# Two-layer hybrid block: latent attention, differential attention, gated recurrence, gated MLP

A Trainium2 kernel in Tile, and a series of changes to it. Each change is traced through the code, then its result is given.

The kernel keeps activations feature-major, eight tiles of 128 features by up to 512 tokens, and runs two layers; the last layer forms queries for 256 tokens only. In each layer, low-rank projections feed sixteen latent-attention heads, eight differential heads and a gated recurrence follow, and the merged branches pass an output projection, a norm and a gated MLP. Every large product is three TensorE matmuls over a high part and a residual (`mm3`), accumulated in PSUM tiles of tags `mm`, `po`, `tr` and `sc`; ScalarE does table functions and copies, VectorE the arithmetic, and the sync queue loads and spills. Projections are Python generators, and `fill` takes steps from `queue` to interleave their instructions with attention. Semaphores come from tracked reads and writes of each tile, and tag slots bound how far work runs ahead.

## The inputs

The reference program's inputs, by name, type and shape:

~~~text
x: float32 [1, 256, 1024]
c: float32 [1, 1024]
ctx: float32 [1, 256, 1024]
c_ctx: float32 [1024]
w_mod: float32 [2, 1024, 6144]
b_mod: float32 [2, 6144]
norm1_g: float32 [2, 1024]
norm2_g: float32 [2, 1024]
w_in: float32 [2, 1024, 8864]
conv_w: float32 [2, 4, 1024]
conv_b: float32 [2, 1024]
lru_wa: float32 [2, 2, 8, 128, 128]
lru_ba: float32 [2, 2, 1024]
lru_wi: float32 [2, 2, 8, 128, 128]
lru_bi: float32 [2, 2, 1024]
lru_lambda: float32 [2, 2, 1024]
mla_qn_g: float32 [2, 384]
mla_w_uq: float32 [2, 384, 1536]
mla_kvn_g: float32 [2, 256]
mla_w_ukv: float32 [2, 256, 2048]
mla_q_g: float32 [2, 96]
mla_k_g: float32 [2, 96]
diff_q_g: float32 [2, 64]
diff_k_g: float32 [2, 64]
diff_lambda: float32 [2, 4, 64]
diff_subln_g: float32 [2, 128]
w_br_a: float32 [2, 1024, 1024]
w_br_b: float32 [2, 1024, 1024]
w_br_c: float32 [2, 1024, 1024]
w_out: float32 [2, 1024, 1024]
w_ffn_in: float32 [2, 1024, 5632]
w_ffn_out: float32 [2, 2816, 1024]
~~~

## The kernel

This version passes the check below. Parts that the changes do not touch are left out, as marked.

~~~python
import math
from collections import deque
from contextlib import ExitStack
import concourse.bass as bass
import concourse.tile as tile
from concourse import mybir
from concourse.masks import make_identity
from concourse._compat import with_exitstack
F32 = mybir.dt.float32
F32R = mybir.dt.float32r
I32 = mybir.dt.int32
AF = mybir.ActivationFunctionType
ALU = mybir.AluOpType
AX = mybir.AxisListType
PSUM = bass.MemoryType.PSUM
P = 128
D = 1024
KT = 8
SEQ = 256
CTX = 256
T = SEQ + CTX
LAYERS = 2
HID = 2816
FT = HID // P
GRID_W = 64
EPS = 1e-6
N1, N2, CW, CB, BA, BI, LA, QN, KVN, SUB, GQ, GK, BM = 0, 8, 16, 48, 56, 72, 88, 104, 107, 109, 110, 111, 112
NPRM = 160
RQ, RK, RDQ, RDK = 0, 32, 64, 128
NROW = 192
W_RX, W_RG, W_MG, W_DQ, W_DK, W_DV, W_BA, W_BB, W_BC, W_OUT, W_G, W_U = 0, 4, 8, 20, 24, 28, 32, 36, 40, 44, 48, 59
NPAIR = 70
WB = 3
PAR = dict(pre=5000, mla=2000, dsc=3000, dit=3000, pace0=0.6, pace1=0.34, rx=0.7, rg=0.7, off=0, wpri=100, na0=(), na1=())
@with_exitstack
def tile_hybrid(ctx: ExitStack, tc: tile.TileContext, xt, cvec, prm, row, dlam, rope, wmod, wfm, wcq, wckv, wuq, wukv, wlru, wfo, out):
    nc = tc.nc
    V = nc.vector
    A = nc.scalar
    G = nc.gpsimd
    const = ctx.enter_context(tc.tile_pool(name="const", bufs=1))
    lay = ctx.enter_context(tc.tile_pool(name="lay", bufs=1))
    sm = ctx.enter_context(tc.tile_pool(name="sm", bufs=4))
    big = ctx.enter_context(tc.tile_pool(name="big", bufs=5))
    wp = ctx.enter_context(tc.tile_pool(name="wp", bufs=WB))
    dram = ctx.enter_context(tc.tile_pool(name="dram", bufs=1, space=bass.MemoryType.DRAM))
    x = big.tile([P, KT, T], F32, tag="big", name="x0")
    for t in range(0, KT, 2):
        nc.sync.dma_start(x[:, t:t + 2, :], xt[:, t:t + 2, :])
    cv = const.tile([P, KT, 2], F32, name="cv")
    nc.sync.dma_start(cv, cvec)
    prmt, modt = [], []
    for l in range(LAYERS):
        pt_ = const.tile([P, NPRM], F32, name=f"prm{l}")
        nc.sync.dma_start(pt_, prm[l])
        prmt.append(pt_)
        modt.append(const.tile([P, 6, 2, KT], F32, name=f"mod{l}"))
    ident = const.tile([P, P], F32, name="ident")
    make_identity(nc, ident)
    ones = const.tile([P, P], F32, name="ones")
    V.memset(ones, 1.0)
    eps1 = const.tile([P, 1], F32, name="eps1")
    V.memset(eps1, EPS)
    def f(ap):
        return ap.bitcast(F32)
    def split(dH, dL, src, scale=None):
        if scale is None:
            A.activation(dH, src, AF.Copy)
            V.tensor_tensor(out=dL, in0=src, in1=f(dH), op=ALU.subtract)
        else:
            A.activation(dH, src, AF.Copy, scale=scale)
            V.scalar_tensor_tensor(out=dL, in0=src, scalar=scale, in1=f(dH), op0=ALU.mult, op1=ALU.subtract)
    ready = deque()
    ring = {"st": 0, "w": 0}
    more = {"st": [], "w": []}
    def stage():
        ring["st"] = (ring["st"] + 1) % (WB + len(more["st"]))
        if ring["st"] < WB:
            return wp.tile([P, 1024], F32, tag="st", name="st")
        return more["st"][ring["st"] - WB]
    def wload(src, n=1024):
# ... lines 82 to 88 left out
        if ring["w"] < WB:
            H = wp.tile([P, 1024], F32R, tag="wh", name="wh")
            L = wp.tile([P, 1024], F32R, tag="wl", name="wl")
        else:
            H, L = more["w"][ring["w"] - WB]
# ... lines 94 to 101 left out
    def ahead(srcs):
        ready.extend([(str(src), *wload(src, n)) for src, n in srcs])
# ... lines 104 to 112 left out
    def mm3(ps, wH, wL, xH, xL, start, stop, skip=False):
        nc.tensor.matmul(ps, wH, xH, start=start, stop=False, skip_group_check=skip)
        nc.tensor.matmul(ps, wH, xL, start=False, stop=False, skip_group_check=skip)
        nc.tensor.matmul(ps, wL, xH, start=False, stop=stop, skip_group_check=skip)
    def rsqrt(ss, scale, eps, n, name, add=None, soon=False):
        v = sm.tile([P, n], F32, tag="rqv", name=name + "v", bufs=2)
        t = sm.tile([P, n], F32, tag="rqt", name=name + "t", bufs=2)
        y = sm.tile([P, n], F32, tag="rqy", name=name, bufs=8)
# ... lines 121 to 138 left out
    def issue_after(b, a):
        tc.add_manual_dep(b.ins, a.ins.name, mybir.DependencyInfo(mybir.DependencyClass.NoSync, mybir.DependencyReason.DATA), reason="one table for all")
    queue = deque()
    credit = [0.0]
    def fill(ns):
        credit[0] += ns
        tc.cur_priority += PAR['off']
        while credit[0] > 0 and queue:
            try:
                credit[0] -= next(queue[0])
            except StopIteration:
                queue.popleft()
        tc.cur_priority -= PAR['off']
        if not queue:
            credit[0] = 0.0
    def flush():
        while queue:
            fill(1e6)
    def run(gen):
        for _ in gen:
            pass
    def mm_ns(n):
        return n / 2.4 + 2.5
    cth = const.tile([P, KT, 2], F32, name="cth")
    A.activation(cth, cv, AF.Tanh, scale=0.5)
    V.tensor_scalar(out=cv, in0=cv, scalar1=0.5, scalar2=None, op0=ALU.mult)
    cs = const.tile([P, KT, 32], F32, name="cs")
    V.memset(cs, 0.0)
    V.scalar_tensor_tensor(out=cs[:, :, 0:2], in0=cth, scalar=1.0, in1=cv, op0=ALU.add, op1=ALU.mult)
    def mod_vector(l, s, pst_, mst):
        ps = pst_("ps_mod")
        for k in range(KT):
            st = stage()
            nc.sync.dma_start(st, wmod[l, k * P:(k + 1) * P, s * D:(s + 1) * D])
            for g in range(4):
                nc.tensor.matmul(
                    ps[32 * g:32 * g + 32, 0:256], cs[:, k, :], st[:, g * 256:(g + 1) * 256],
                    start=(k == 0), stop=(k == KT - 1), tile_position=(0, 32 * g),
                )
            yield 440
        ms = mst()
        A.activation(ms[:, :256], ps[:, 0:256], AF.Copy)
        pst = pst_("pst")
        for j in range(2):
            nc.tensor.transpose(pst[:, j * P:(j + 1) * P], ms[:, j * P:(j + 1) * P], ident)
        m = modt[l]
        for v in range(2):
            for j in range(2):
                V.tensor_tensor(
                    out=m[:, s, v, :].rearrange("p (g j) -> p g j", j=2)[:, :, j],
                    in0=pst[:, j * P:(j + 1) * P].rearrange("p (g r) -> p g r", r=32)[:, :, v],
                    in1=prmt[l][:, BM + s * KT:BM + (s + 1) * KT].rearrange("p (g j) -> p g j", j=2)[:, :, j],
                    op=ALU.add,
                )
        yield 220
    def halves(TQ):
        return [(0, 0, SEQ)] + ([(1, SEQ, T)] if TQ == T else [])
    def norm_stats(TQ, ps, t_sq):
        held = {}
        def sq(x, t, n=1):
            s = t_sq()[:, :n * TQ]
            A.activation(s.rearrange("p (n c) -> p n c", n=n), x[:, t:t + n, :TQ], AF.Square)
            if n == 2:
                V.tensor_tensor(out=s[:, :TQ], in0=s[:, :TQ], in1=s[:, TQ:], op=ALU.add)
                held[t] = s[:, :TQ]
            else:
                held[t] = s
                if t % 2 == 1:
                    V.tensor_tensor(out=held[t - 1], in0=held[t - 1], in1=held.pop(t), op=ALU.add)
        def total(p):
            nc.tensor.matmul(ps[:, :TQ], ones, held.pop(2 * p), start=(p == 0), stop=(p == KT // 2 - 1))
        return sq, total
# ... lines 211 to 214 left out
    def norm_scale(x, t, TQ, rstd, u):
        V.tensor_tensor(out=u[:, :TQ], in0=x[:, t, :TQ], in1=rstd[:, :TQ], op=ALU.mult)
    def norm_gain(l, TQ, gcol, ssc):
        am = sm.tile([P, 2, KT], F32, tag="am", name="am", bufs=2)
# ... lines 219 to 225 left out
    def big_pair(name, TQ):
        if TQ == T:
            return [big.tile([P, KT, T], F32R, tag="big", name=name + c) for c in "HL"]
        b = big.tile([P, KT, 2, TQ], F32R, tag="big", name=name)
        return b[:, :, 0, :], b[:, :, 1, :]
    def fm_block(l, widx, i):
        return wfm[l, widx + i // 2, i % 2], 1024
    def gemm_fm(l, widx, npair, xH, xL, TQ, ps_, consume, k_first=False):
        one = 2 * TQ <= 512
        for p in range(npair):
            if one:
                ps = ps_("ps0").rearrange("p (j n) -> p j n", j=2)
                pss = [ps[:, j, :] for j in range(2)]
            else:
                pss = [ps_(f"ps{j}")[:, :TQ] for j in range(2)]
            for hf in range(2):
                H, L = wload(*fm_block(l, widx, 2 * p + hf))
                H = H.rearrange("p (k n) -> p k n", n=256)
                L = L.rearrange("p (k n) -> p k n", n=256)
                order = [(j, kk) for kk in range(4) for j in range(2)] if k_first and p == 0 else [(j, kk) for j in range(2) for kk in range(4)]
                for i, (j, kk) in enumerate(order):
                    k = hf * 4 + kk
                    mm3(pss[j], H[:, kk, j * P:(j + 1) * P], L[:, kk, j * P:(j + 1) * P], xH[:, k, :TQ], xL[:, k, :TQ],
                        k == 0 and not (one and j == 1), k == KT - 1 and not (one and j == 0), one)
                    if k == KT - 1:
                        if not one:
                            consume(2 * p + j, 1, pss[j].unsqueeze(1))
                        elif j == 1:
                            consume(2 * p, 2, ps)
                    if i % 4 == 3:
                        yield 12 * mm_ns(TQ)
    def gemm_tm(l, widx, xH, xL, toks, ps_, consume):
        pss = [ps_(f"pst{i}").rearrange("p (t n) -> p t n", t=2) for i in range(len(toks) // 2)]
        for hf in range(2):
            H, L = wload(wfm[l, widx, hf])
            H = H.rearrange("p (k n) -> p k n", n=256)
            L = L.rearrange("p (k n) -> p k n", n=256)
# ... lines 263 to 270 left out
    def layer_params(l, t_tmp):
        pm = prmt[l]
        lam_init = lam_inits[l]
        rw = lay.tile([P, NROW], F32, tag="rw", name="rw")
        nc.sync.dma_start(rw, row[l])
        def lt(shape, name):
            return lay.tile(shape, F32, tag=name, name=name)
# ... lines 278 to 316 left out
        sv = lt([P, 16], "sv")
        V.tensor_scalar(out=sv, in0=ey, scalar1=2.0, scalar2=None, op0=ALU.add)
        V.reciprocal(out=sv, in_=sv)
        V.tensor_tensor(out=sv, in0=sv, in1=ey, op=ALU.mult)
        s2 = lt([P, 16], "s2")
        V.tensor_tensor(out=s2, in0=sv, in1=sv, op=ALU.mult)
        po = lt([P, 16], "po")
        V.memset(po, 1.0 / 19)
        for n in range(17, 0, -2):
            V.tensor_tensor(out=po, in0=po, in1=s2, op=ALU.mult)
            V.tensor_scalar(out=po, in0=po, scalar1=1.0 / n, scalar2=None, op0=ALU.add)
        V.tensor_tensor(out=po, in0=po, in1=sv, op=ALU.mult)
        V.tensor_scalar(out=ax, in0=la, scalar1=-1.0, scalar2=0.0, op0=ALU.mult, op1=ALU.max)
        nsp = lt([P, 2, KT], "nsp")
        V.scalar_tensor_tensor(out=nsp.rearrange("p a b -> p (a b)"), in0=po, scalar=2.0, in1=ax, op0=ALU.mult, op1=ALU.add)
        V.tensor_scalar(out=nsp, in0=nsp, scalar1=-4.0, scalar2=None, op0=ALU.mult)
        hb = lt([P, 2, 2, KT], "hb")
        V.tensor_scalar(out=hb.rearrange("p a b c -> p (a b c)"), in0=pm[:, BA:BA + 32], scalar1=0.5, scalar2=None, op0=ALU.mult)
        return rw, tabs, gkk, gsub, nlam, nsp, hb
    xspill = dram.tile([P, KT, T], F32, name="xspill")
    yspill = dram.tile([P, KT, T], F32, name="yspill")
    for l in range(LAYERS):
        last = l == LAYERS - 1
        TQ = SEQ if last else T
        qtoks = [0, 1] if last else [0, 1, 2, 3]
        nq = len(qtoks)
        alltoks = [0, 1, 2, 3]
        pm, md = prmt[l], modt[l]
        with ExitStack() as c1:
            wk = c1.enter_context(tc.tile_pool(name=f"wk{l}", bufs=2, reuse_waits="tile"))
            pp = c1.enter_context(tc.tile_pool(name=f"pp{l}", bufs=1, space=PSUM, reuse_waits="tile"))
            def tmp(tag, bufs, shape=(P, 512), dt=F32, name=None):
                return wk.tile(list(shape), dt, tag=tag, name=name or tag, bufs=bufs)
            def t_tok(name):
                return tmp("tok", 8, (P, 384), name=name)
            def t_qk(name, dt=F32R):
                return tmp("qk", 6, dt=dt, name=name)
            def t_cq(name, dt=F32R):
                return tmp("cq", 10, dt=dt, name=name)
            def t_v(name, dt=F32R):
                return tmp("v", 6, dt=dt, name=name)
            def t_p(name):
                return tmp("p", 4, name=name)
            def t_pt(name, dt=F32R):
                return tmp("pt", 6, dt=dt, name=name)
            def t_sc():
                return tmp("sc", 2, name="scr")
            def ps_mm(name):
                return pp.tile([P, 512], F32, tag="mm", name=name, bufs=3)
            def ps_po(name):
                return pp.tile([P, 512], F32, tag="po", name=name, bufs=1)
            def ps_tr(name):
                return pp.tile([P, 512], F32, tag="tr", name=name, bufs=2)
            def ps_sc(name):
                return pp.tile([P, 512], F32, tag="sc", name=name, bufs=2)
            lr_first = [(wckv[l, c], 576) for c in range(3)]
            if l == 0:
                rw, tabs, gkk, gsub, nlam, nsp, hb = layer_params(0, t_sc)
                ps_n, rstd = ps_po("ps_norm"), t_v("rstd", F32)
                sq, total = norm_stats(T, ps_n, lambda: t_p("sq"))
                for t in range(KT):
                    sq(x, t)
                    if t % 2 == 1:
                        total(t // 2)
                for t in range(0, KT, 2):
                    nc.sync.dma_start(xspill[:, t:t + 2, :], x[:, t:t + 2, :])
                norm_rstd(T, ps_n, rstd)
                for t in range(KT):
                    norm_scale(x, t, T, rstd, x[:, t, :])
                run(mod_vector(0, 0, ps_mm, t_sc))
                run(mod_vector(0, 1, ps_mm, t_sc))
                ahead(lr_first)
                hH = big.tile([P, KT, T], F32R, tag="big", name="hH")
                hL = big.tile([P, KT, T], F32R, tag="big", name="hL")
# ... lines 391 to 393 left out
            if last:
                room = big.tile([P, 4, 1024], F32R, tag="big", name="room")
                more["w"] = [(room[:, 0, :], room[:, 1, :]), (room[:, 2, :], room[:, 3, :])]
            oH, oL = big_pair("o", TQ)
            acc = big.tile([P, KT, T], F32, tag="big", name="acc")
            if last:
                flat = acc.rearrange("p k t -> p (k t)")
                more["st"] = [flat[:, i * 1024:(i + 1) * 1024] for i in (2, 3)]
                acc = flat[:, :KT * TQ].rearrange("p (k t) -> p k t", k=KT)
            def rope_tm(dst, src, tb, tt, H, n):
                c = tb[:, 0, tt, :].unsqueeze(1).to_broadcast([P, H, n])
                V.tensor_tensor(out=dst, in0=src, in1=c, op=ALU.mult)
                t2 = tmp("rp", 1, (P, 256), name="rp")
                t2v = t2[:, :H * n].rearrange("p (h d) -> p h d", h=H)
                for e in range(2):
# ... lines 409 to 413 left out
                    )
                V.tensor_tensor(out=dst, in0=dst, in1=t2v, op=ALU.add)
            def softmax_raw(S, sc_ap, dst, total=None):
                st = sm.tile([P, 4], F32, tag="st4", name="st4", bufs=12)
                V.tensor_reduce(out=st[:, 0:1], in_=S, axis=AX.X, op=ALU.max, negate=True)
                V.tensor_tensor(out=st[:, 1:2], in0=st[:, 0:1], in1=sc_ap, op=ALU.mult)
                A.activation(dst, S, AF.Exp, scale=sc_ap, bias=st[:, 1:2], accum_out=st[:, 2:3] if total is None else total)
                if total is None:
                    V.reciprocal(out=st[:, 3:4], in_=st[:, 2:3])
                return st[:, 3:4]
# ... lines 424 to 451 left out
            def scores(qH, qL, kH, kL, tt, K):
                S = ps_sc("S")
# ... lines 454 to 457 left out
            krr = lay.tile([P, 4, 32], F32, tag="krr", name="krr")
            sskr = lay.tile([P, 4], F32, tag="sskr", name="sskr")
            def low_rank(wsrc, n, nf, toks, gcol, pss, extra, res):
                nf_c = nf * P
                for c in range(4):
                    H, L = wload(wsrc[l, c], 2 * n)
                    H = H[:, :2 * n].rearrange("p (k n) -> p k n", n=n)
                    L = L[:, :2 * n].rearrange("p (k n) -> p k n", n=n)
                    for tt in toks:
                        for kk in range(2):
                            k = 2 * c + kk
                            mm3(pss[tt][:, :n], hH[:, k, tt * P:(tt + 1) * P], hL[:, k, tt * P:(tt + 1) * P], H[:, kk, :], L[:, kk, :], k == 0, k == KT - 1)
                        yield 6 * mm_ns(n)
                nt = len(toks)
                ss = sm.tile([P, 4], F32, tag="lrss", name="lrss", bufs=2)
                us = {}
                for tt in toks:
                    scr = t_sc()
                    A.activation(scr[:, :nf_c], pss[tt][:, :nf_c], AF.Square, accum_out=ss[:, tt:tt + 1])
                    u = t_tok("lru")
                    A.activation(u[:, :n], pss[tt][:, :n], AF.Copy)
                    us[tt] = u
                rs = rsqrt(ss[:, :nt], 1.0 / nf_c, EPS, nt, "lrs")
                yield 1
                for tt in toks:
                    V.tensor_scalar(out=us[tt][:, :nf_c], in0=us[tt][:, :nf_c], scalar1=rs[:, tt:tt + 1], scalar2=None, op0=ALU.mult)
                    if extra is not None:
                        extra(tt, us[tt])
                for i in range(nf):
                    pt = ps_tr("lrt")
                    for tt in toks:
                        nc.tensor.transpose(pt[:, tt * P:(tt + 1) * P], us[tt][:, i * P:(i + 1) * P], ident)
                    rH, rL = t_cq("rH"), t_cq("rL")
                    split(rH[:, :nt * P], rL[:, :nt * P], pt[:, :nt * P], scale=pm[:, gcol + i:gcol + i + 1])
                    res.append((rH, rL))
                    yield 4 * 109
            def kr_part(tt, u):
                kr = u[:, 256:288]
                scr = t_sc()
# ... lines 497 to 502 left out
            def mla_uq(g):
                HA, LA_ = wload(wuq[l, g, :, 0:768], 768)
                HB, LB = wload(wuq[l, g, :, 768:1152], 384)
                wq = [(HA[:, 0:384], LA_[:, 0:384]), (HA[:, 384:768], LA_[:, 384:768]), (HB[:, :384], LB[:, :384])]
                ssq = sm.tile([P, 4, 4], F32, tag="ssq", name="ssq", bufs=2)
# ... lines 508 to 527 left out
            def mla_kv(pr):
                H, L = wload(wukv[l, pr // 2].rearrange("p (i n) -> p i n", i=2)[:, pr % 2, :], 512)
                H = H[:, :512].rearrange("p (k n) -> p k n", k=2)
                L = L[:, :512].rearrange("p (k n) -> p k n", k=2)
                vH, vL = t_v("vH"), t_v("vL")
                ssk = sm.tile([P, 4, 2], F32, tag="ssk", name="ssk", bufs=2)
                ks, kk = {}, []
                for i in range(2):
                    ps = ps_mm("pskv")
                    for tt in (2 * i, 2 * i + 1):
                        for k in range(2):
                            mm3(ps[:, (tt % 2) * 256:(tt % 2) * 256 + 256], ckvT[k][0][:, tt * P:(tt + 1) * P], ckvT[k][1][:, tt * P:(tt + 1) * P], H[:, k, :], L[:, k, :], k == 0, k == 1)
                    psv = ps.rearrange("p (t h c) -> p t h c", t=2, h=2)
                    scv = t_sc()[:, :256].rearrange("p (t h c) -> p t h c", t=2, h=2)
                    A.activation(scv, psv[:, :, :, 0:64], AF.Square)
                    kt_ = t_tok("kt")
                    kv_ = kt_.rearrange("p (t h d) -> p t h d", t=2, h=2)
                    A.activation(kv_[:, :, :, 0:64], psv[:, :, :, 0:64], AF.Copy)
                    dv_ = [w_[:, 2 * i * P:2 * (i + 1) * P].rearrange("p (t h c) -> p t h c", t=2, h=2) for w_ in (vH, vL)]
                    split(dv_[0], dv_[1], psv[:, :, :, 64:128])
# ... lines 548 to 559 left out
            def mla_prep(h):
                qs, ks = mq[h // 4][0], mk[h // 2]
                ptq = ps_tr("trq")
                for tt in qtoks:
                    nc.tensor.transpose(ptq[:96, tt * P:(tt + 1) * P], qs[tt].rearrange("p (h d) -> p h d", d=96)[:, h % 4, :], ident)
                qH, qL = t_qk("qH"), t_qk("qL")
                split(qH[:96, :TQ], qL[:96, :TQ], ptq[:96, :TQ])
                ptk = ps_tr("trk")
                for tt in range(4):
                    nc.tensor.transpose(ptk[:96, tt * P:(tt + 1) * P], ks[tt][:, h % 2, :], ident)
                kH, kL = t_qk("kH"), t_qk("kL")
                split(kH[:96, :], kL[:96, :], ptk[:96, :], scale=gkk[:96])
                mqk[h] = (qH, qL, kH, kL)
            def mla_sc(h):
                rq = mq[h // 4][1]
                pl, pc = [], []
                for tt in qtoks:
                    S = scores(*mqk[h], tt, slice(0, 96))
                    p_ = pc[0][1] if tt == 3 else t_p("pr")
                    dst = p_[:, :512] if tt < 2 else p_[:, (tt - 2) * 256:(tt - 1) * 256]
                    r = softmax_raw(S, rq[:, tt, h % 4:h % 4 + 1], dst)
                    if tt in PAR['na%d' % l]:
                        A.activation(dst, dst, AF.Copy, scale=r)
                    else:
                        V.tensor_scalar(out=dst, in0=dst, scalar1=r, scalar2=None, op0=ALU.mult)
                    if tt < 2:
                        pl.append(dst)
                    else:
                        pc.append((dst, p_))
                mpr[h] = (pl, [a for a, _ in pc])
            def mla_pt(h):
                mpt[h] = probs_T(*mpr.pop(h))
            def mla_pv(h):
                if h % 2:
                    mo[0] = ps_po("po")
                pv(mo[0], *mv[h // 2], mpt.pop(h), 0, P if h % 2 else 64)
                if h % 2 == 0:
                    split(oH[:, h // 2, :TQ], oL[:, h // 2, :TQ], mo[0][:, :TQ])
            def gate_acc(t, n, ps):
                A.activation(acc[:, t:t + n, :TQ], ps, AF.Tanh, scale=0.5)
            def proj_acc(t, n, ps):
                V.scalar_tensor_tensor(out=acc[:, t:t + n, :TQ], in0=acc[:, t:t + n, :TQ], scalar=1.0, in1=ps, op0=ALU.add, op1=ALU.mult)
            ckvT, cqT = [], []
            queue.append(gemm_fm(l, W_MG + 4, 4, hH, hL, TQ, ps_mm, gate_acc))
            gk = low_rank(wckv, 288, 2, alltoks, KVN, [ps_mm("lr"), ps_mm("lr"), ps_mm("lr"), ps_po("lr")], kr_part, ckvT)
            for _ in range(17):
                next(gk)
            gq = low_rank(wcq, 384, 3, qtoks, QN, [ps_sc("lr"), ps_sc("lr")] + ([] if last else [ps_tr("lr"), ps_tr("lr")]), None, cqT)
            for _ in range(4 * nq + 1):
                next(gq)
            run(gk)
            fill(PAR['pre'])
            g = mla_kv(0)
            next(g), next(g)
            run(gq)
            run(g)
            fill(PAR['pre'])
            run(mla_uq(0))
            fill(PAR['pre'])
            mla_prep(1)
            fill(PAR['pre'])
            for i in range(17):
                if i > 0:
# ... lines 623 to 625 left out
                if i < 15:
                    mla_prep(i + 1 ^ 1)
                if i % 2 == 0 and i < 14:
                    run(mla_kv(i // 2 + 1))
                if i % 4 == 2 and i < 14:
                    run(mla_uq(i // 4 + 1))
                fill(PAR['mla'])
                if i > 0:
                    mla_pv(i - 1 ^ 1)
            flush()
            dq_, dk_, drq, dvv, dqk, dpr, dpt, dsub, ds0 = {}, {}, {}, {}, {}, {}, {}, {}, {}
            def diff_proj(hp):
                def qk_tm(tt0, ps, ss, store, key, ro):
# ... lines 639 to 654 left out
                ssq = sm.tile([P, 4, 4], F32, tag="ssq", name="dssq", bufs=2)
                ssk = sm.tile([P, 4, 4], F32, tag="dssk", name="dssk", bufs=2)
# ... lines 657 to 670 left out
                yield from gemm_tm(l, W_DV + hp, hH, hL, alltoks, ps_mm, v_tm)
            def need(hp, d):
                while hp not in d:
                    credit[0] = 0.0
                    fill(1)
# ... lines 676 to 689 left out
            def diff_sc(h, ns):
                s0 = sm.tile([P, 4], F32, tag="s0", name="s0", bufs=4)
                ds0[h] = s0
                hp, hh = divmod(h, 2)
                qk = dqk.pop(h)
                rq = drq[hp]
                pl, pc = [], []
                for tt in qtoks:
                    p1 = pc[0][1] if tt == 3 else t_p("dp1")
                    sl = slice(0, 512) if tt < 2 else slice((tt - 2) * 256, (tt - 1) * 256)
                    p2 = t_p("dp2")
                    rr = []
                    for m, dst, total in ((0, p1[:, sl], s0[:, tt:tt + 1]), (1, p2[:, sl], None)):
                        S = scores(*qk, tt, slice(64 * m, 64 * m + 64))
                        rr.append(softmax_raw(S, rq[:, tt, 2 * hh + m:2 * hh + m + 1], dst, total))
                    V.scalar_tensor_tensor(out=rr[1], in0=rr[1], scalar=s0[:, tt:tt + 1], in1=nlam, op0=ALU.mult, op1=ALU.mult)
                    V.scalar_tensor_tensor(out=p1[:, sl], in0=p2[:, sl], scalar=rr[1], in1=p1[:, sl], op0=ALU.mult, op1=ALU.add)
                    if tt < 2:
                        pl.append(p1[:, sl])
                    else:
                        pc.append((p1[:, sl], p1))
                    fill(ns)
                dpr[h] = (pl, [a for a, _ in pc])
            def diff_pv(h):
                o = ps_po("po")
                pv(o, *dvv[h // 2][h % 2], dpt.pop(h), 0, P)
                u = t_cq("so", F32)
                A.activation(u[:, :TQ], o[:, :TQ], AF.Copy)
                pt = ps_tr("subt")
                for tt in qtoks:
                    nc.tensor.transpose(pt[:, tt * P:(tt + 1) * P], u[:, tt * P:(tt + 1) * P], ident)
                scr = t_sc()
                A.activation(scr[:, :TQ], pt[:, :TQ], AF.Square)
                ss = sm.tile([P, 4], F32, tag="lrss", name="subss", bufs=2)
                V.tensor_reduce(out=ss[:, :nq], in_=scr[:, :TQ].rearrange("p (t d) -> p t d", d=P), axis=AX.X, op=ALU.add)
                s0 = ds0.pop(h)
                V.scalar_tensor_tensor(out=s0[:, :nq], in0=s0[:, :nq], scalar=EPS, in1=s0[:, :nq], op0=ALU.mult, op1=ALU.mult)
                rs = rsqrt(ss[:, :nq], 1.0 / P, None, nq, "subr", add=s0[:, :nq], soon=True)
                V.tensor_tensor(out=u[:, :TQ].rearrange("p (t d) -> p t d", d=P), in0=pt[:, :TQ].rearrange("p (t d) -> p t d", d=P), in1=rs.unsqueeze(2).to_broadcast([P, nq, P]), op=ALU.mult)
                dsub[h] = u
            def diff_sub(h):
                u = dsub.pop(h)
                pt = ps_tr("subt2")
                for tt in qtoks:
                    nc.tensor.transpose(pt[:, tt * P:(tt + 1) * P], u[:, tt * P:(tt + 1) * P], ident)
                split(oH[:, h, :TQ], oL[:, h, :TQ], pt[:, :TQ], scale=gsub)
            def gelu2(j, n, ps, ge):
                e = t_qk("ge", F32)[:, :n * TQ].rearrange("p (n c) -> p n c", n=n)
                A.activation(e, ps, AF.Square)
                V.tensor_scalar(out=e, in0=e, scalar1=0.044715, scalar2=1.0, op0=ALU.mult, op1=ALU.add)
                V.tensor_tensor(out=e, in0=e, in1=ps, op=ALU.mult)
                A.activation(e, e, AF.Tanh, scale=math.sqrt(2.0 / math.pi))
                V.scalar_tensor_tensor(out=e, in0=e, scalar=1.0, in1=ps, op0=ALU.add, op1=ALU.mult)
                for i in range(n):
                    ge[j + i] = e[:, i, :]
            def rnn_conv(t, ps, st):
                xr = t_p("xr")
                A.activation(xr, ps, AF.Copy)
                xc = t_cq("xc", F32)
                xr3 = xr.rearrange("p (s t) -> p s t", s=2)
                xc3 = xc.rearrange("p (s t) -> p s t", s=2)
                w = [pm[:, CW + 8 * j + t:CW + 8 * j + t + 1] for j in range(4)]
                A.activation(xc, xr, AF.Identity, scale=w[2], bias=pm[:, CB + t:CB + t + 1])
                for j in (0, 1, 3):
                    o_ = j - 2
                    d0, d1 = max(0, -o_), SEQ - max(0, o_)
                    V.scalar_tensor_tensor(out=xc3[:, :, d0:d1], in0=xr3[:, :, d0 + o_:d1 + o_], scalar=w[j], in1=xc3[:, :, d0:d1], op0=ALU.mult, op1=ALU.add)
                xH, xL = t_qk("xH"), t_qk("xL")
                split(xH, xL, xc)
                st.append((t, xc, xH, xL))
            def rnn_rec(pair, H, L):
                four = []
                for t, xc, xH, xL in pair:
                    for r in range(2):
                        th = []
                        for z in range(2):
                            pg = ps_sc("pg")
                            mm3(pg, H[:, z, r, t % 2, :], L[:, z, r, t % 2, :], xH, xL, True, True)
                            tz = t_pt("tz", F32)
                            A.activation(tz, pg, AF.Tanh, scale=0.5, bias=hb[:, z, r, t:t + 1])
                            th.append(tz)
                        a, tn = t_cq("a", F32), th[0]
                        sp = nsp[:, r, t:t + 1]
                        A.activation(a, th[0], AF.Exp, scale=sp, bias=sp)
                        A.activation(tn, th[0], AF.Tanh, scale=sp, bias=sp)
                        a2 = t_sc()
                        A.activation(a2, a, AF.Square)
# ... lines 777 to 781 left out
                for t, r, a, tn, g in four:
                    issue_after(A.activation(tn, tn, AF.Sqrt, scale=-0.25), root)
                lat, cx = slice(0, SEQ), slice(SEQ, T)
                hs = {}
# ... lines 786 to 793 left out
                    if r == 0:
                        hs = hh
                    else:
                        V.tensor_tensor(out=hs[:, :TQ], in0=hs[:, :TQ], in1=hh[:, :TQ], op=ALU.add)
                        st_y[t] = hs
            st_y = {}
            def rnn_rx(p, st):
                yield from gemm_fm(l, W_RX + p, 1, hH, hL, T, ps_mm, lambda j, n, ps: rnn_conv(2 * p + j, ps[:, 0, :], st))
            def rnn_rg(p):
                H, L = wload(wlru[l, p])
                H = H.rearrange("p (z r n d) -> p z r n d", z=2, r=2, n=2)
                L = L.rearrange("p (z r n d) -> p z r n d", z=2, r=2, n=2)
                ge = {}
                yield from rnn_rec(rst[p], H, L)
                yield from gemm_fm(l, W_RG + p, 1, hH, hL, TQ, ps_mm, lambda j, n, ps: gelu2(j, n, ps, ge))
                for j in range(2):
                    t = 2 * p + j
                    V.tensor_tensor(out=ge[j], in0=ge[j], in1=st_y[t][:, :TQ], op=ALU.mult)
                    nc.sync.dma_start(yspill[:, t, :TQ], ge[j])
            rst = [[] for _ in range(4)]
            gts = {}
            def branch_gate(mgi, p):
                def gate(j, n, ps):
                    gt = t_v("gt", F32)[:, :n * TQ].rearrange("p (n c) -> p n c", n=n)
                    gts[mgi, 2 * p + j] = gt
                    A.activation(gt, ps, AF.Tanh, scale=0.5)
                yield from gemm_fm(l, W_MG + mgi * 4 + p, 1, hH, hL, TQ, ps_mm, gate)
            def branch_proj(widx, mgi, p, after=None):
                def proj(j, n, ps):
                    t = 2 * p + j
                    gt = gts.pop((mgi, t))
                    V.scalar_tensor_tensor(out=gt, in0=gt, scalar=1.0, in1=ps, op0=ALU.add, op1=ALU.mult)
                    V.tensor_tensor(out=acc[:, t:t + n, :TQ], in0=acc[:, t:t + n, :TQ], in1=gt, op=ALU.add)
                    if after is not None:
                        after(t + n - 1)
                yield from gemm_fm(l, widx + p, 1, oH, oL, TQ, ps_mm, proj)
            queue.append(diff_proj(0))
            need(0, dk_)
            run(gemm_fm(l, W_BB, 2, oH, oL, TQ, ps_mm, proj_acc))
            diff_prep(0)
            queue.append(gemm_fm(l, W_BB + 2, 2, oH, oL, TQ, ps_mm, lambda t, n, ps: proj_acc(4 + t, n, ps)))
            for i in range(10):
                if i % 2 == 0 and i < 6:
                    queue.append(diff_proj(i // 2 + 1))
                if i == 7:
                    queue.append(rnn_rx(0, rst[0]))
                    queue.append(branch_gate(2, 0))
                if i < 7:
                    diff_prep(i + 1)
                if 0 < i < 9:
                    dpt[i - 1] = probs_T(*dpr.pop(i - 1))
                if i < 8:
                    diff_sc(i, PAR['dsc'])
                if i > 1:
                    diff_sub(i - 2)
                if i < 6:
                    need((i + 2) // 2, dk_)
                if 0 < i < 9:
                    diff_pv(i - 1)
                fill(PAR['dit'])
            flush()
            for s in range(2, 6) if l == 0 else range(3, 6):
                slow.append(mod_vector(l, s, ps_tr, t_sc))
            pace[0] = PAR['pace0']
            for p in range(4):
                queue.append(branch_proj(W_BC, 2, p))
                queue.append(branch_gate(2, p + 1) if p < 3 else branch_gate(0, 0))
                if p < 3:
                    for ns in rnn_rx(p + 1, rst[p + 1]):
                        fill(ns * PAR['rx'])
                for ns in rnn_rg(p):
                    fill(ns * PAR['rg'])
            flush()
            for t in range(KT):
                y = t_cq("y", F32)
                nc.sync.dma_start(y[:, :TQ], yspill[:, t, :TQ])
                split(oH[:, t, :TQ], oL[:, t, :TQ], y[:, :TQ], scale=0.5)
            mm_ = {}
            def merged(t):
                if t % 2 == 1 and t > 1:
                    if not mm_:
                        mm_["H"], mm_["L"] = big_pair("m", TQ)
                    for t_ in (t - 3, t - 2) + ((t - 1, t) if t == KT - 1 else ()):
                        split(mm_["H"][:, t_, :TQ], mm_["L"][:, t_, :TQ], acc[:, t_, :TQ], scale=0.5)
            run(branch_gate(0, 1))
            for p in range(4):
# ... lines 880 to 884 left out
            x = big.tile([P, KT, T], F32, tag="big", name="x1")
            for t in range(KT):
                nc.sync.dma_start(x[:, t, :TQ], xspill[:, t, :TQ])
            def resid(s):
                def go(t, n, ps):
                    for i in range(n):
                        for v, c0, c1_ in halves(TQ):
                            V.scalar_tensor_tensor(out=x[:, t + i, c0:c1_], in0=ps[:, i, c0:c1_], scalar=md[:, s, v, t + i:t + i + 1], in1=x[:, t + i, c0:c1_], op0=ALU.mult, op1=ALU.add)
                return go
            ps_n, rstd = ps_po("ps_norm"), t_cq("rstd", F32)
            sq, total = norm_stats(TQ, ps_n, lambda: t_p("sq"))
            def out_tile(t, n, ps):
                resid(2)(t, n, ps)
                sq(x, t, n)
            for i, _ in enumerate(gemm_fm(l, W_OUT, 4, mH, mL, TQ, ps_mm, out_tile, True)):
                if i % 4 == 1 and i > 4:
                    total(i // 4 - 1)
            pace[0] = 0.0
            ahead([fm_block(l, W_G, i) for i in range(2)])
            total(3)
            slow_step(100)
            norm_rstd(TQ, ps_n, rstd)
            am = norm_gain(l, TQ, N2, 4)
# ... lines 908 to 912 left out
        with ExitStack() as c1:
            wk = c1.enter_context(tc.tile_pool(name=f"fk{l}", bufs=4, reuse_waits="tile"))
            pp = c1.enter_context(tc.tile_pool(name=f"fp{l}", bufs=6, space=PSUM, reuse_waits="tile"))
            def ps_mm(name):
                return pp.tile([P, 512], F32, tag="mm", name=name)
            def ps_md(name):
                return pp.tile([P, 512], F32, tag="md", name=name, bufs=2)
            def t_f(tag, bufs):
                return wk.tile([P, 512], F32, tag=tag, name=tag, bufs=bufs)
            if not last:
                for s in range(3):
                    slow.append(mod_vector(l + 1, s, ps_md, lambda: t_f("sq", 3)))
                pace[0] = PAR['pace1']
            aH, aL, both = {}, {}, {}
            a0, a1 = big_pair("a", TQ)
            for j in range(FT):
                if j < KT:
                    aH[j], aL[j] = a0[:, j:j + 1, :TQ], a1[:, j:j + 1, :TQ]
                elif not last:
                    aH[j] = wk.tile([P, 1, T], F32R, tag="aH", name="aH", bufs=FT - KT)
                    aL[j] = wk.tile([P, 1, T], F32R, tag="aL", name="aL", bufs=FT - KT)
                elif j % 2 == 0:
                    tH = wk.tile([P, 2, TQ], F32R, tag="aH", name="aH", bufs=(FT - KT) // 2)
                    tL = wk.tile([P, 2, TQ], F32R, tag="aL", name="aL", bufs=(FT - KT) // 2)
                    aH[j], aL[j], aH[j + 1], aL[j + 1] = tH[:, 0:1, :], tL[:, 0:1, :], tH[:, 1:2, :], tL[:, 1:2, :]
                    both[j] = (tH, tL)
                if last and j < KT and j % 2 == 0:
                    both[j] = (a0[:, j:j + 2, :TQ], a1[:, j:j + 2, :TQ])
            for p in range(FT // 2):
                gp = {}
                def act(j, n, ps):
                    th = t_f("th", 4)[:, :n * TQ].rearrange("p (n c) -> p n c", n=n)
                    A.activation(th, ps, AF.Tanh, scale=0.5)
                    V.scalar_tensor_tensor(out=th, in0=th, scalar=1.0, in1=ps, op0=ALU.add, op1=ALU.mult)
                    gp[j] = th
                def up(j, n, ps):
                    t = 2 * p + j
                    V.tensor_tensor(out=gp[j], in0=gp[j], in1=ps, op=ALU.mult)
                    split(*(both[t] if n == 2 else (aH[t], aL[t])), gp[j], scale=0.5)
                run(gemm_fm(l, W_G + p, 1, h2H, h2L, TQ, ps_mm, act, p == 0))
                run(gemm_fm(l, W_U + p, 1, h2H, h2L, TQ, ps_mm, up))
                if p == 2 and not last:
                    rw, tabs, gkk, gsub, nlam, nsp, hb = layer_params(l + 1, lambda: t_f("sq", 3))
            if not last:
                ps_n, rstd = ps_md("ps_norm"), t_f("rstd", 1)
                sq, total = norm_stats(T, ps_n, lambda: t_f("sq", 3))
            for q in range(2):
                pss = [ps_mm(f"po{j}") for j in range(4)]
                for c in range(FT // 2):
                    H, L = wload(wfo[l, q, c])
                    H = H.rearrange("p (k n) -> p k n", n=512)
                    L = L.rearrange("p (k n) -> p k n", n=512)
                    for j in range(4):
                        for kk in range(2):
                            k = 2 * c + kk
                            mm3(pss[j][:, :TQ], H[:, kk, j * P:(j + 1) * P], L[:, kk, j * P:(j + 1) * P], aH[k][:, 0, :], aL[k][:, 0, :], k == 0, k == FT - 1)
                    if q == 1 and c in (1, 2) and not last:
                        total(c - 1)
                for j in range(4):
                    resid(5)(4 * q + j, 1, pss[j].unsqueeze(1))
# ... lines 973 to 977 left out
            if not last:
# ... lines 979 to 985 left out
                hH = big.tile([P, KT, T], F32R, tag="big", name="hH")
                hL = big.tile([P, KT, T], F32R, tag="big", name="hL")
# ... lines 988 to 993 left out
def _pack(inputs):
# ... lines 995 to 997 left out
    def cols(a, n):
        return np.ascontiguousarray(a.reshape(n, P).T)
    def pairs(w):
        K, N = w.shape
        return w.reshape(2, 4, P, N // 256, 256).transpose(3, 0, 2, 1, 4).reshape(N // 256, 2, P, 1024)
# ... lines 1003 to 1007 left out
        def pad(v):
            return np.concatenate([v, np.zeros(P - v.shape[0], f32)])[:, None]
# ... lines 1010 to 1043 left out
_INS = ["xt", "cvec", "prm", "row", "dlam", "rope", "wmod", "wfm", "wcq", "wckv", "wuq", "wukv", "wlru", "wfo"]
def kernel(**inputs):
# ... lines 1046 to 1050 left out
    args = [nc.dram_tensor(n, arrays[n].shape, mybir.dt.from_np(arrays[n].dtype), kind="ExternalInput").ap() for n in _INS]
    args.append(nc.dram_tensor("out", (P, KT, SEQ), F32, kind="ExternalOutput").ap())
# ... lines 1053 to 1058 left out
~~~

## The check

Each version is built for the chip and then run in the instruction-level simulator with its race detector on. The run must end, and the outputs must be finite and agree with the reference within bounds. A version can fail by a data race (a PSUM bank conflict among them), a semaphore race, a deadlock, NaN or inf, wrong values, a read of memory that it has not written, or a refusal by the build. The simulator fills memory that was never written with NaN and refuses most reads of bytes that still belong to an earlier tile. Tile gives a tile its slot at its first write; tiles of one tag take their slots in the order in which the code first writes them, while other ready work may be reordered; a deadlock over slots is found when the kernel is built.

## Change 1, to the kernel above

~~~diff
--- before.py
+++ after.py
@@ -31,7 +31,7 @@
 W_RX, W_RG, W_MG, W_DQ, W_DK, W_DV, W_BA, W_BB, W_BC, W_OUT, W_G, W_U = 0, 4, 8, 20, 24, 28, 32, 36, 40, 44, 48, 59
 NPAIR = 70
 WB = 3
-PAR = dict(pre=5000, mla=2000, dsc=3000, dit=3000, pace0=0.6, pace1=0.34, rx=0.7, rg=0.7, off=0, wpri=100, na0=(), na1=())
+PAR = dict(pre=5000, mla=2000, dsc=3000, dit=3000, pace0=0.6, pace1=0.34, rx=0.7, rg=0.7, off=0, wpri=100, na0=(), na1=(0, 1), ps0=(3, 1, 2, 2), ps1=(3, 1, 2, 2), pg='s')
 @with_exitstack
 def tile_hybrid(ctx: ExitStack, tc: tile.TileContext, xt, cvec, prm, row, dlam, rope, wmod, wfm, wcq, wckv, wuq, wukv, wlru, wfo, out):
     nc = tc.nc
@@ -362,13 +362,13 @@
             def t_sc():
                 return tmp("sc", 2, name="scr")
             def ps_mm(name):
-                return pp.tile([P, 512], F32, tag="mm", name=name, bufs=3)
+                return pp.tile([P, 512], F32, tag="mm", name=name, bufs=PAR["ps%d" % l][0])
             def ps_po(name):
-                return pp.tile([P, 512], F32, tag="po", name=name, bufs=1)
+                return pp.tile([P, 512], F32, tag="po", name=name, bufs=PAR["ps%d" % l][1])
             def ps_tr(name):
-                return pp.tile([P, 512], F32, tag="tr", name=name, bufs=2)
+                return pp.tile([P, 512], F32, tag="tr", name=name, bufs=PAR["ps%d" % l][2])
             def ps_sc(name):
-                return pp.tile([P, 512], F32, tag="sc", name=name, bufs=2)
+                return pp.tile([P, 512], F32, tag="sc", name=name, bufs=PAR["ps%d" % l][3])
             lr_first = [(wckv[l, c], 576) for c in range(3)]
             if l == 0:
                 rw, tabs, gkk, gsub, nlam, nsp, hb = layer_params(0, t_sc)
@@ -601,7 +601,7 @@
                 V.scalar_tensor_tensor(out=acc[:, t:t + n, :TQ], in0=acc[:, t:t + n, :TQ], scalar=1.0, in1=ps, op0=ALU.add, op1=ALU.mult)
             ckvT, cqT = [], []
             queue.append(gemm_fm(l, W_MG + 4, 4, hH, hL, TQ, ps_mm, gate_acc))
-            gk = low_rank(wckv, 288, 2, alltoks, KVN, [ps_mm("lr"), ps_mm("lr"), ps_mm("lr"), ps_po("lr")], kr_part, ckvT)
+            gk = low_rank(wckv, 288, 2, alltoks, KVN, [ps_mm("lr"), ps_mm("lr"), ps_tr("lr") if last and PAR["ps1"][0] < 3 else ps_mm("lr"), ps_po("lr")], kr_part, ckvT)
             for _ in range(17):
                 next(gk)
             gq = low_rank(wcq, 384, 3, qtoks, QN, [ps_sc("lr"), ps_sc("lr")] + ([] if last else [ps_tr("lr"), ps_tr("lr")]), None, cqT)
@@ -763,7 +763,8 @@
                     for r in range(2):
                         th = []
                         for z in range(2):
-                            pg = ps_sc("pg")
+                            npg[0] += 1
+                            pg = (PAR["pg"][npg[0] % len(PAR["pg"])] == "t" and ps_tr or PAR["pg"][npg[0] % len(PAR["pg"])] == "p" and ps_po or ps_sc)("pg")
                             mm3(pg, H[:, z, r, t % 2, :], L[:, z, r, t % 2, :], xH, xL, True, True)
                             tz = t_pt("tz", F32)
                             A.activation(tz, pg, AF.Tanh, scale=0.5, bias=hb[:, z, r, t:t + 1])
@@ -797,6 +798,7 @@
                         V.tensor_tensor(out=hs[:, :TQ], in0=hs[:, :TQ], in1=hh[:, :TQ], op=ALU.add)
                         st_y[t] = hs
             st_y = {}
+            npg = [0]
             def rnn_rx(p, st):
                 yield from gemm_fm(l, W_RX + p, 1, hH, hL, T, ps_mm, lambda j, n, ps: rnn_conv(2 * p + j, ps[:, 0, :], st))
             def rnn_rg(p):
~~~

The change moves PSUM buffer counts into `PAR`, makes the third `gk` tile and the `pg` pool selectable, and sets `na1=(0, 1)`, so layer 1's softmax rows in `mla_sc` are scaled by an activation. Two things are to be checked: whether `A.activation(dst, dst, AF.Copy, scale=r)` applies each row's finished reciprocal to `dst`, and whether the `PAR` tuples and selectors keep every PSUM tag within eight banks without a slot deadlock.

Layer 1 has `qtoks` equal to `[0, 1]`, so both its rows take the activation; `na0=()` keeps layer 0 on `V.tensor_scalar`. In `softmax_raw`, `Exp` writes `dst` and sums into `st[:, 2:3]`, `V.reciprocal` writes `st[:, 3:4]`, and that column is `r`. The Trainium skill's "ScalarE: Activation LUTs" gives `func(scale * in + bias)` with a per-partition scale operand, a form `split` already uses with `AF.Copy`. The copy reads `dst` and `r`, so tracked dependencies place it after both writers, and each row is scaled once.

A `[P, 512]` F32 tile is 2 KiB, one bank, and 3+1+2+2 is eight, the count on the skill's "PSUM — Partial Sum Buffer" page. `3 < 3` is false, so `gk` still takes three `mm` tiles and one `po`. Its seventeenth step copies all four into `u` before any queued `ps_mm` write. Index `npg[0] % 1` always finds `'s'`, so `pg` stays in `sc`, read by one `Tanh`. Counts, tags and first-write order are thus the base kernel's, so no new circle of waits forms.

Verdict: it passes the check.

Result: the version passed the check.

## Change 2, to the kernel above

This one passes the check and is taken as given; a later change starts from it.

~~~diff
--- before.py
+++ after.py
@@ -31,7 +31,7 @@
 W_RX, W_RG, W_MG, W_DQ, W_DK, W_DV, W_BA, W_BB, W_BC, W_OUT, W_G, W_U = 0, 4, 8, 20, 24, 28, 32, 36, 40, 44, 48, 59
 NPAIR = 70
 WB = 3
-PAR = dict(pre=5000, mla=2000, dsc=3000, dit=3000, pace0=0.6, pace1=0.34, rx=0.7, rg=0.7, off=0, wpri=100, na0=(), na1=())
+PAR = dict(pre=5000, mla=2000, dsc=3000, dit=3000, pace0=0.6, pace1=0.34, rx=0.7, rg=0.7, off=0, wpri=100)
 @with_exitstack
 def tile_hybrid(ctx: ExitStack, tc: tile.TileContext, xt, cvec, prm, row, dlam, rope, wmod, wfm, wcq, wckv, wuq, wukv, wlru, wfo, out):
     nc = tc.nc
@@ -578,10 +578,7 @@
                     p_ = pc[0][1] if tt == 3 else t_p("pr")
                     dst = p_[:, :512] if tt < 2 else p_[:, (tt - 2) * 256:(tt - 1) * 256]
                     r = softmax_raw(S, rq[:, tt, h % 4:h % 4 + 1], dst)
-                    if tt in PAR['na%d' % l]:
-                        A.activation(dst, dst, AF.Copy, scale=r)
-                    else:
-                        V.tensor_scalar(out=dst, in0=dst, scalar1=r, scalar2=None, op0=ALU.mult)
+                    V.tensor_scalar(out=dst, in0=dst, scalar1=r, scalar2=None, op0=ALU.mult)
                     if tt < 2:
                         pl.append(dst)
                     else:
~~~

## Change 3, on top of change 1

~~~diff
--- before.py
+++ after.py
@@ -578,10 +578,7 @@
                     p_ = pc[0][1] if tt == 3 else t_p("pr")
                     dst = p_[:, :512] if tt < 2 else p_[:, (tt - 2) * 256:(tt - 1) * 256]
                     r = softmax_raw(S, rq[:, tt, h % 4:h % 4 + 1], dst)
-                    if tt in PAR['na%d' % l]:
-                        A.activation(dst, dst, AF.Copy, scale=r)
-                    else:
-                        V.tensor_scalar(out=dst, in0=dst, scalar1=r, scalar2=None, op0=ALU.mult)
+                    V.tensor_scalar(out=dst, in0=dst, scalar1=r, scalar2=None, op0=ALU.mult)
                     if tt < 2:
                         pl.append(dst)
                     else:
~~~

The change removes the activation branch of the row scaling in `mla_sc`, so every `dst` is scaled by `V.tensor_scalar`, while `na0` and `na1` stay in `PAR`. Two things are to be checked: whether layer 1's `dst` is multiplied by the finished reciprocal `r` before `probs_T` reads it, and whether the entries `na0` and `na1` left in `PAR` have no reader that depends on the removed branch.

`mla_sc` calls `softmax_raw(S, rq[:, tt, h % 4:h % 4 + 1], dst)` without `total`, so `Exp` on ScalarE fills `dst` and `st[:, 2:3]`, and `V.reciprocal` then writes `st[:, 3:4]`, returned as `r`. For layer 1's rows 0 and 1, `V.tensor_scalar` now reads `dst` and `r` and writes `dst`. The reciprocal and the scaling share an engine, and the Trainium skill's "VectorE: DVE Perf Modes" says a per-partition scalar made by the preceding op needs a semaphore. That read-after-write on `st` is tracked, as is the one on `dst`, so both waits exist. The single multiply comes before `pl.append(dst)`, and `mla_pt` hands that list to `probs_T`, whose reads of `dst` follow the write.

The removed test looked up `na0` or `na1`. Both keys stay in `PAR`, so a lookup still succeeds, and `fill`, the pace settings and the `ps_` helpers use other keys. The removed branch allocated no tile and returned no value; its only effect was the in-place product that `V.tensor_scalar` now makes.

Verdict: it passes the check.

Result: the version passed the check.

## Change 4, on top of change 2

~~~diff
--- before.py
+++ after.py
@@ -794,6 +794,7 @@
                         V.tensor_tensor(out=hs[:, :TQ], in0=hs[:, :TQ], in1=hh[:, :TQ], op=ALU.add)
                         st_y[t] = hs
             st_y = {}
+            npg = [0]
             def rnn_rx(p, st):
                 yield from gemm_fm(l, W_RX + p, 1, hH, hL, T, ps_mm, lambda j, n, ps: rnn_conv(2 * p + j, ps[:, 0, :], st))
             def rnn_rg(p):
@@ -894,8 +895,8 @@
                 resid(2)(t, n, ps)
                 sq(x, t, n)
             for i, _ in enumerate(gemm_fm(l, W_OUT, 4, mH, mL, TQ, ps_mm, out_tile, True)):
-                if i % 4 == 1 and i > 4:
-                    total(i // 4 - 1)
+                if i in (9, 13, 17):
+                    total((i - 9) // 4)
             pace[0] = 0.0
             ahead([fm_block(l, W_G, i) for i in range(2)])
             total(3)
~~~

The change adds a list `npg` and schedules `total(0)`, `total(1)` and `total(2)` for indices 9, 13 and 17 of the `W_OUT` loop. Two things are to be checked: whether the `gemm_fm` generator yields at all three indices in both layers, so that `ps_n` sums all four pairs, and whether `held[2 * p]` is complete whenever `total(p)` pops it.

`gemm_fm(l, W_OUT, 4, ...)` runs four pairs, two halves each, eight `(j, kk)` steps per half, and yields when `i % 4 == 3`. That is 4 × 2 × 2 = 16 yields, so `enumerate` gives indices 0 to 15. `one` alters the `start` and `stop` flags and the `consume` calls, not the yields, so both layers have the same count. Index 9 issues `total(0)`, 13 issues `total(1)`, and index 17 never comes. After the loop `total(3)` closes the group, so `total(2)` is never issued.

Pair p is consumed by index 4p + 3, so its squares are in `held[2 * p]` by then: index 3 for pair 0, 7 for pair 1, 15 for pair 3. The three pops that happen are of complete entries, and `held[4]` is left behind. `npg = [0]` emits no instruction.

`ps_n` therefore sums 768 of the 1024 squared features, omitting tiles 4 and 5 of `x`. `norm_rstd(TQ, ps_n, rstd)` works from a sum that is too small, and the MLP's normalised input is wrongly scaled in both layers.

Verdict: it gives wrong values.

Result: the version gave wrong values.

~~~text
output 0 (1, 256, 1024): relative error 3.697e-01 (under 2e-2 is asked for); farthest at (0, 191, 195): -271.16546630859375 for -180.93063354492188
~~~
